# A change to a kernel

A Trainium2 kernel in raw Bass. Each change is traced through the code before it is run; then its result is given, and at the end why.

## The inputs

From the reference program:

~~~python
D_MODEL = 1024
BATCH = 1
SEQ = 512
DEPTH = 2
N_MIXERS = 4
RMS_EPS = 1e-6
LN_EPS = 1e-5
SSD_EXPAND = 2
SSD_D_INNER = SSD_EXPAND * D_MODEL
SSD_HEAD_DIM = 64
SSD_N_HEADS = SSD_D_INNER // SSD_HEAD_DIM
SSD_N_GROUPS = 8
SSD_HEADS_PER_GROUP = SSD_N_HEADS // SSD_N_GROUPS
SSD_D_STATE = 128
SSD_CONV = 4
SSD_CHUNK = 128
SSD_BC_DIM = SSD_N_GROUPS * SSD_D_STATE
SSD_CONV_DIM = SSD_D_INNER + 2 * SSD_BC_DIM
SSD_IN_DIM = SSD_D_INNER + SSD_CONV_DIM + SSD_N_HEADS
CONF_WIDTH = D_MODEL
CONF_KERNEL = 31
LRU_WIDTH = 1280
LRU_BLOCK = 256
LRU_N_BLOCKS = LRU_WIDTH // LRU_BLOCK
LRU_CONV = 4
LRU_C = 8.0
SGU_CHUNK = 128
SGU_FFN = 4 * D_MODEL
SGU_HALF = SGU_FFN // 2
SGU_GROUPS = 8
SGU_GROUP_DIM = SGU_HALF // SGU_GROUPS
FFN_HIDDEN = 2816
FFN_CONV = 3
_first_inputs = first_inputs
_narrow_inputs = first_inputs
DEPTH_2 = 1
MEM_LEN = 256
MLA_HEADS = 8
QK_NOPE = 64
QK_ROPE = 32
V_HEAD = 64
Q_LORA = 256
KV_LORA = 256
ROPE_THETA = 10000.0
Q_BLOCK = 128
S5_GROUP_CH = 16
def setup_inputs(seed=0):
    out = dict(first_inputs(seed))
    for name, value in second_inputs(seed + 1).items():
        if name != "x":
            out[name + "_2"] = value
    return out
def setup_inputs(seed=0):
    import zlib
    import numpy as np
    out = dict(_drawn_inputs(seed))
    spreads = {}
    factors = {}
    for name, (base, spread) in spreads.items():
        noise = np.random.default_rng([zlib.crc32(name.encode()), seed]).standard_normal(out[name].shape)
        drawn = base * np.exp(spread * noise) if base else spread * noise
        out[name] = __import__('jax').numpy.asarray(drawn.astype(out[name].dtype))
    for name, factor in factors.items():
        out[name] = (out[name] * factor).astype(out[name].dtype)
    return out
~~~

## The kernel

This version passes the check below. Parts that the changes do not touch are left out, as marked.

~~~python
from contextlib import ExitStack
import numpy as np
import concourse.bass as bass
from concourse import mybir
F32 = mybir.dt.float32
F32R = mybir.dt.float32r
BF16 = mybir.dt.bfloat16
I32 = mybir.dt.int32
ALU = mybir.AluOpType
ACT = mybir.ActivationFunctionType
AX = mybir.AxisListType
P = 128
T = 512
D = 1024
NK = D // P
TC = T // P
NSLOT = 2
NBANK = 4
SLOT = 8 * 512
# ... lines 20 to 30 left out
class Count:
# ... lines 32 to 38 left out
    def enter(self, i, per):
        self.s0, self.per, self.dyn = self.s, per, i * per
    def leave(self, n):
        assert self.s - self.s0 == self.per, (self.s - self.s0, self.per)
        self.s, self.dyn = self.s0 + n * self.per, 0
def at(ap, i):
    return ap[:, i, :] if isinstance(i, int) else ap[:, bass.ds(i, 1), :].squeeze(1)
def col(ap, i):
    return ap[:, i:i + 1] if isinstance(i, int) else ap[:, bass.ds(i, 1)]
# ... lines 48 to 51 left out
        self.rows, self.base, self.n = [], {}, 0
    def add(self, name, ap):
        n = ap.shape[0]
        self.base[name] = self.n
# ... lines 56 to 80 left out
def build(nc, A, out):
    ctx = ExitStack()
    with ctx:
        def sb(name, shape, dt=F32):
            return ctx.enter_context(nc.sbuf_tensor(name, shape, dt))
        def sb2(name, shape):
            with nc.sbuf_tensor(name + "_r", shape, F32R) as r:
                pass
            return sb(name, shape), r
        def sem(name):
            return ctx.enter_context(nc.semaphore(name))
# ... lines 92 to 110 left out
        ident = sb("ident", [P, P])
        ones = sb("ones", [P, P])
        tri = sb("tri", [P, P])
# ... lines 114 to 127 stand in the diff
            n = int(np.prod(shape))
            if dt == BF16:
                n = (n + 1) // 2
            a = top[0]
            top[0] += n
            assert top[0] <= ARENA, (top[0], ARENA)
            ap = arena[:, a:a + n]
            if dt != F32:
                ap = ap.bitcast(dt)
            if len(shape) == 2:
                ap = ap.rearrange("p (a b) -> p a b", b=shape[1])
            elif len(shape) == 3:
                ap = ap.rearrange("p (a b c) -> p a b c", b=shape[1], c=shape[2])
            return ap
        def carve_r(*shape):
            a = top[0]
            ap = carve(*shape)
            r = arena_r[:, a:top[0]]
            return ap, r if len(shape) == 1 else r.rearrange("p (a b) -> p a b", b=shape[1])
# ... lines 147 to 150 left out
        tp = [ctx.enter_context(nc.psum_tensor(f"tp{i}", [P, T], F32)) for i in range(NBANK)]
        mp = [ctx.enter_context(nc.psum_tensor(f"mp{i}", [P, T], F32)) for i in range(4)]
# ... lines 153 to 177 left out
        top[0] = 0
# ... lines 179 to 203 left out
        top[0] = ARENA - NSLOT * SLOT
        flat = lambda b: b[:].rearrange("p a b -> p (a b)")
# ... lines 206 to 209 left out
        top[0] = NBANK * T + 16 * T
        yhi = carve_r(16, T)
        top[0] = NBANK * T
        y_lo = carve_r(16, T)
        top[0] = NBANK * T
# ... lines 215 to 217 left out
        top[0] = NBANK * T
        ff_lo = carve_r(FFN_TILES, T)
        top[0] = NBANK * T
# ... lines 221 to 226 left out
        top[0] = NBANK * T
# ... lines 228 to 243 left out
        top[0] = second_top
# ... lines 245 to 260 left out
        top[0] = second_top
# ... lines 262 to 284 left out
        top[0] = ARENA - 4 * T
        us_hi, us_lo = carve_r(4, T), (us, us_r)
        top[0] = ARENA - NK * T
        gm_hi, gm_lo = carve_r(NK, T), (gm, gm_r)
        top[0] = NBANK * T
        memk = carve(2, D)
# ... lines 291 to 296 left out
        vx = carve(2, T)
        ox = carve(4, T)
# ... lines 299 to 326 stand in the diff
        rtmp = carve(TC * NE)
        m8 = carve(TC * 8, 8)
        gsc = carve(TC, 8)
        gmask = carve(TC, 8)
        gpair = carve(TC * 8, 8)
        geq = carve(TC * 8, 8)
# ... lines 333 to 340 stand in the diff
        ssil = [carve(T) for _ in range(2)]
        zrow = carve(D)
        top[0] = 0
        fin = [carve(D) for _ in range(4)]
        g3 = carve(D)
        b3 = carve(D)
# ... lines 347 to 349 left out
        top[0] = 0
        xtab = nc.dram_tensor("xtab", (NTOK + P, D), F32).ap()
        ytab = nc.dram_tensor("ytab", (NTOK + P, D), F32).ap()
        ALPHA = float(2.0 ** 0.25)
        MLA_SCALE = float(96 ** -0.5)
        X_SCALE = float(128 ** -0.5)
        att = [{k: sem(f"{n}_{k}") for k in ("scores", "masked", "exped", "normed", "turned", "evac", "pv", "out")}
# ... lines 357 to 361 left out
        sin_ready = sem("sin_ready")
        head_q = sem("head_q")
# ... lines 364 to 386 stand in the diff
        fin_in = sem("fin_in")
        fin_ready = sem("fin_ready")
        var_ready, rs_ready = sem("var_ready"), sem("rs_ready")
        wait_taken = sem("wait_taken")
        moe_row = sem("moe_row")
        moe_again = sem("moe_again")
        block = ctx.enter_context(nc.Block())
        GPER = {"pe": 13, "act": 15, "dve": 20}
        core = {e: sem(f"ssd_core_{e}") for e in GPER}
# ... lines 396 to 408 left out
        def _(sp):
# ... lines 410 to 481 left out
            def ffn(layer):
                up, down = A["f_up_w"][layer], A["f_down_w"][layer]
# ... lines 484 to 538 left out
            for two in range(2):
                half = slice(64 * two, 64 * two + 64)
                ld = A["s5_log_dt_2"][0].rearrange("(j two) -> two j", two=2)
                sp.dma_start(ldt[half, :], ld[two, :].partition_broadcast(64), allow_slow_non_contiguous=True).then_inc(in3, 16)
                for dst, name in ((bre, "s5_b_re_2"), (bim, "s5_b_im_2")):
                    v = A[name][0].rearrange("(j two) p h -> two p j h", two=2)
                    sp.dma_start(dst[half, :, :], v[two]).then_inc(in3, 16)
# ... lines 546 to 563 left out
            for e in done:
                sp.wait_ge(done[e], 36)
# ... lines 566 to 602 stand in the diff
                sp.wait_ge(done[e], 40)
            sp.dma_start(g3, A["ln3_g_2"][0].partition_broadcast(P)).then_inc(fin_in, 16)
# ... lines 605 to 613 left out
        def _(pool):
            ph = Count()
            chain = Count()
            def link(ins):
                chain.inc()
                ins.then_inc(pool_chain, 1)
                pool.wait_ge(pool_chain, chain.v)
            def select(m, op, base, step, ch):
                link(nc.gpsimd.memset(m[:], 0.0 if op == ALU.not_equal else 1.0))
                link(nc.gpsimd.affine_select(out=m[:], in_=m[:], compare_op=op, fill=1.0 if op == ALU.not_equal else 0.0,
                                             base=base, pattern=[[step, P]], channel_multiplier=ch))
# ... lines 625 to 635 left out
            nc.gpsimd.iota(iot, pattern=[[1, T]], base=0, channel_multiplier=0, allow_small_or_imprecise_dtypes=True)
            for _ in range(24, 37):
                phase_end(pool, "pool", ph)
            G = nc.gpsimd
# ... lines 640 to 647 stand in the diff
            for n in range(2 * TC):
                before = TOK_TILES + 2 * n if n < TC else RES_TILES + 2 * (n - TC)
# ... lines 650 to 653 left out
                G.dma_start(tab[c * P:(c + 1) * P, :], tokb[n % 2]).then_inc(tok_out, 16)
            pool.wait_ge(tok_out, 16 * (2 + 2 * TC))
            phase_end(pool, "pool", ph)
            phase_end(pool, "pool", ph)
# ... lines 658 to 663 stand in the diff
                pool.nop().then_inc(wait_taken, 1)
# ... lines 665 to 696 stand in the diff
            with pool.Else():
                pool.nop()
# ... lines 699 to 701 left out
        def _(pe):
# ... lines 703 to 850 left out
            pe.nop().then_inc(core["pe"], GPER["pe"])
# ... lines 852 to 937 left out
            def attention(s, n_items, per_head, blocks, q, k, v, o, probs, turned, before):
                for n in range(n_items + 3):
                    if n < n_items:
# ... lines 941 to 944 left out
                        nc.tensor.matmul(mp[n % 2][:, 0:nb * P], q(n), k(n, nb), start=True, stop=True).then_inc(s["scores"], 1)
                    m = n - 2
                    if 0 <= m < n_items:
# ... lines 948 to 952 left out
                        ins.then_inc(s["turned"], 1)
# ... lines 954 to 1040 left out
            ins.then_inc(rt["logits"], 1)
# ... lines 1042 to 1057 left out
            for c in range(TC):
                ins = nc.tensor.matmul(mp[2][:, 0:NE], ones[:], mask[:, c * NE:(c + 1) * NE], start=c == 0, stop=c == TC - 1)
            ins.then_inc(rt["pos"], 1)
            phase_end(pe, "pe", ph)
            def pos(x):
                return None if isinstance(x, int) and x <= 0 else x
            def wait(s, x):
                if pos(x) is not None:
                    pe.wait_ge(s, x)
            def m_idx(e, n, b):
# ... lines 1068 to 1127 stand in the diff
                with pe.Fori(0, 3) as bb:
                    with pe.Fori(0, NE) as e:
# ... lines 1130 to 1138 stand in the diff
            phase_end(pe, "pe", ph)
        @block.scalar
        def _(act):
# ... lines 1142 to 1145 left out
            chain = Count()
            def link(ins):
                chain.inc()
                ins.then_inc(act_chain, 1)
                act.wait_ge(act_chain, chain.v)
            def take(dst, func=ACT.Copy, bias=None, lo=0, hi=P, n=T, scale=1.0):
# ... lines 1152 to 1154 left out
                nc.scalar.activation(dst, b[lo:hi, 0:n], func, scale=scale, **kw).then_inc(tile_evac, 1)
# ... lines 1156 to 1162 left out
            def split_half(r, hi, a, b):
                nc.scalar.activation(hi[r][1][:, a:b], wring[r][:, a:b], ACT.Copy).then_inc(whi_ready, 1)
# ... lines 1165 to 1173 left out
            def split_x(x, hi, ks):
                for kk in ks:
                    nc.scalar.activation(hi[1][:, kk, :], x[0][:, kk, :], ACT.Copy).then_inc(xhi_ready, 1)
            def split_both(hi, k, n, x, xhi):
                r = slot_in()
                half = -(-k // 2)
# ... lines 1180 to 1203 left out
            def ssd_rows(g, js):
                for j in js:
                    nc.scalar.activation(acsm[j % 2][0:HEADS, :], acsT[0:HEADS, :], ACT.Copy,
                                         scale=col(ident[0:HEADS, :], 4 * g + j)).then_inc(core["act"], 1)
            def ssd_group(g, b, feed):
# ... lines 1209 to 1211 left out
                for ct in range(2):
# ... lines 1213 to 1215 left out
                    nc.scalar.activation(dst, src, ACT.Copy).then_inc(core["act"], 1)
                act.wait_ge(core["pe"], pe0 + 3)
                nc.scalar.activation(btk, mp[2][:].rearrange("p (c n) -> p c n", n=P), ACT.Copy).then_inc(core["act"], 1)
# ... lines 1219 to 1256 left out
            act.nop().then_inc(core["act"], GPER["act"])
            act.nop().then_inc(silu_ready, NBANK)
# ... lines 1259 to 1368 left out
            def head_take(h):
# ... lines 1370 to 1378 left out
                nc.scalar.activation(kh[b][64:96, :], kro[64:96, :], ACT.Copy).then_inc(sin_ready, 1)
            def attention(s, n_items, blocks, scale, probs, turned, nmx, rsm, after):
                for n in range(n_items + 2):
# ... lines 1382 to 1388 left out
                    if m >= 0:
                        act.wait_ge(s["turned"], m + 1)
# ... lines 1391 to 1404 left out
            act.nop().then_inc(s5_a, 1)
# ... lines 1406 to 1465 left out
            phase_end(act, "act", ph)
            layer_norm(NK, xc, uT, hT, ACT.Identity, lambda kk: pc("ln2_b", kk))
# ... lines 1468 to 1473 stand in the diff
                        if n >= 2 and half == 0:
                            act.wait_ge(tok_out, 16 * (n - 1 + 2))
                        take(tokb[n % 2][:, 512 * half:512 * half + 512])
# ... lines 1477 to 1485 left out
            phase_end(act, "act", ph)
            phase_end(act, "act", ph)
# ... lines 1488 to 1537 stand in the diff
            for c in range(TC):
                act.wait_ge(var_ready, c + 1)
# ... lines 1540 to 1542 left out
        def _(dve):
            ph = Count()
            chain = Count()
# ... lines 1546 to 1548 left out
            def link(ins):
                chain.inc()
                ins.then_inc(dve_chain, 1)
                dve.wait_ge(dve_chain, chain.v)
            slots = Count(8)
            nw, nx = Count(), Count()
            def split_half(r, hi, a, b):
                dve.wait_ge(whi_ready, nw.v + 1)
                V.tensor_tensor(wlo[r][:, a:b], wring[r][:, a:b], hi[r][1][:, a:b].bitcast(F32), ALU.subtract).then_inc(wlo_ready, 1)
# ... lines 1558 to 1563 left out
            def split_x(x, hi, ks):
                for kk in ks:
                    dve.wait_ge(xhi_ready, nx.v + 1)
                    V.tensor_tensor(x[1][:, kk, :], x[0][:, kk, :], hi[1][:, kk, :].bitcast(F32), ALU.subtract).then_inc(xlo_ready, 1)
                    nx.inc()
            def split_both(hi, k, n, x, xhi):
                r = slots.s % NSLOT
                slots.inc()
                half = -(-k // 2)
# ... lines 1573 to 1583 left out
            def layer_norm(k, src, centred, gain, n=T):
# ... lines 1585 to 1587 left out
                for kk in range(k):
                    V.tensor_tensor(centred[:, kk, :], src[:, kk, :], rinv[:, 0:n], ALU.subtract).then_inc(xc_ready, 1)
# ... lines 1590 to 1619 left out
            def ssd_group(g, b, feed):
# ... lines 1621 to 1623 left out
                V.tensor_tensor(cbm, m3, tri[:].unsqueeze(1).broadcast_to([P, TC, P]), ALU.mult).then_inc(core["dve"], 1)
# ... lines 1625 to 1664 left out
            dve.nop().then_inc(conv_ready, NBANK)
# ... lines 1666 to 1691 left out
            V.tensor_tensor(dend, mp[2][:, 0:P], acs, ALU.subtract).then_inc(dend_ready, 1)
# ... lines 1693 to 1695 left out
            dve.nop().then_inc(core["dve"], GPER["dve"])
# ... lines 1697 to 1724 left out
            def ffn(layer):
# ... lines 1726 to 1728 left out
                def pair(p, b):
# ... lines 1730 to 1739 left out
                    V.tensor_tensor(at(ffa, p), sgate[b % 2][:], acc[(2 * b + 1) % NBANK][:], ALU.mult).then_inc(glu_ready, 1)
# ... lines 1741 to 1758 left out
            dve.nop().then_inc(glu_ready, 2)
# ... lines 1760 to 1765 left out
            for j0 in range(0, NK, 2):
# ... lines 1767 to 1773 left out
                for t in range(CONF_TAPS):
                    for j in pair:
# ... lines 1776 to 1779 left out
                        else:
                            dve.wait_ge(dve_chain, chain.v - 1)
# ... lines 1782 to 1837 left out
            def attention(s, n_items, per_head, blocks, causal, scale, probs, mx, nmx, rsm, rrc, out_tile, after):
                for n in range(n_items + 1):
                    if n < n_items:
                        nb = blocks(n)
                        dve.wait_ge(s["scores"], n + 1)
                        if n >= 3:
                            dve.wait_ge(s["turned"], n - 2)
# ... lines 1845 to 1907 left out
            for dst, a, b, op in ((bda, bre, bim, ALU.subtract), (bdb, bim, bre, ALU.add)):
                link(V.tensor_tensor(btmp, b, wide(11), ALU.mult))
                link(V.tensor_tensor(y5.rearrange("p (a b) -> p a b", b=32)[:, :, 0:16], a, wide(10), ALU.mult))
                for two in range(2):
                    half = slice(64 * two, 64 * two + 64)
# ... lines 1913 to 1921 left out
            def phases(j):
# ... lines 1923 to 1929 left out
                for n, (dst, shift) in enumerate(dsts):
                    ins = V.tensor_tensor(dst, wtb[n], dst, ALU.subtract).then_inc(s5_ph, 1)
# ... lines 1932 to 1971 left out
            for m in range(NK):
# ... lines 1973 to 1980 left out
                dve.nop().then_inc(conv_ready, 1)
# ... lines 1982 to 2008 left out
            dve.wait_ge(rt["scores"], 1)
# ... lines 2010 to 2030 left out
            link(V.tensor_tensor(e8(sel), e8(sel), gm_flat.unsqueeze(2).broadcast_to([P, TC * 8, 8]), ALU.mult))
            link(V.tensor_tensor(e8(sel), e8(sel), gflat.unsqueeze(2).broadcast_to([P, TC * 8, 8]), ALU.add))
# ... lines 2033 to 2035 left out
            for c in range(TC):
                ins = V.match_replace(rtmp[:, c * NE:(c + 1) * NE], m8[:, c, :], sel[:, c * NE:(c + 1) * NE], -3e38)
            link(ins)
            link(V.tensor_tensor(mask, rtmp, sel, ALU.not_equal))
            link(V.tensor_tensor(rtmp, scr, mask, ALU.mult))
# ... lines 2041 to 2047 stand in the diff
                tiles.inc()
# ... lines 2049 to 2053 left out
                dve.nop().then_inc(conv_ready, 1)
                dve.nop().then_inc(glu_ready, 1)
            for m in range(NK):
                dve.wait_ge(tile_evac, tiles.v + 1)
                r = raw[tiles.s % NBANK][:, PAD:PAD + T]
                V.scalar_tensor_tensor(sq[:, m, :], hT[:, m, :], ALPHA, r, ALU.mult, ALU.add).then_inc(conv_ready, 1)
                tiles.inc()
                nconv.inc()
# ... lines 2062 to 2067 stand in the diff
            link(V.tensor_scalar(pflat, pflat, -1.0, None, ALU.add))
            link(V.tensor_reduce(cntf, mp[2][:, 0:NE], AX.X, ALU.max))
            link(V.tensor_copy(cnti, cntf))
            phase_end(dve, "dve", ph)
# ... lines 2072 to 2138 stand in the diff
            for c in range(TC):
                dve.wait_ge(fin_in, 16 * (3 + c))
                for half in range(2):
                    ins = V.bn_stats(bst[:, 2 * c + half, :], fin[c][:, 512 * half:512 * half + 512])
# ... lines 2143 to 2146 left out
                link(V.tensor_scalar(fin[c], fin[c], mv[:, c, 0:1], rs3[:, c:c + 1], ALU.subtract, ALU.mult))
# ... lines 2148 to 2165 left out
~~~

## The check

Each version is built for the chip and then run in the instruction-level simulator with its race detector on. The run must end, and the outputs must be finite and agree with the reference within bounds. A version can fail by a data race, a semaphore race, a deadlock, NaN or inf, wrong values, a read of memory that it has not written, or a refusal by the build. The simulator fills memory that was never written with NaN and refuses most reads of bytes that still belong to an earlier tile. The race detector takes semaphore waits and drains, with what follows from them, as order. Queue order serves between TensorE's matmuls and transposes, except in the row-tile case below; on another engine it does not order a compute instruction's write after an earlier compute instruction's read, whatever the distance. It also counts as data races, when nothing orders them, two engines on one PSUM bank and 32-partition quadrant, reads included; two matmuls from different row tiles of one tiling mode into one bank and quadrant; and two Pool instructions in which different Q7 cores both read or both write the same 16 partitions, the cores being counted from each operand's start partition. A wait on an engine's compute instruction covers its earlier compute instructions. Most reads of SBUF or PSUM bytes last written under another tensor's name are refused, padding included.

## Change 1, to the kernel above

~~~diff
--- before.py
+++ after.py
@@ -114,14 +114,14 @@
         stri = sb("stri", [P, P])
         kc = sb("kc", [P, 4])
         pcol = sb("pcol", [P, NPB * P])
-        hT = sb("hT", [P, NK, T])
+        hT, hT_r = sb2("hT", [P, NK, T])
         uT, uT_r = sb2("uT", [P, NK, T])
         sq, sq_r = sb2("sq", [P, NK, T])
         wring, wlo = zip(*[sb2(f"wring{r}", [P, SLOT]) for r in range(NSLOT)])
         raw = [sb(f"raw{r}", [P, PAD + T]) for r in range(NBANK)]
         std = sb("std", [P, T])
         rinv = sb("rinv", [P, T])
-        ARENA = 27900
+        ARENA = 28080
         arena, arena_r = sb2("arena", [P, ARENA])
         top = [0]
         def carve(*shape, dt=F32, at_=None):
@@ -299,28 +299,37 @@
         xpb = [carve(256) for _ in range(3)]
         xpt = [carve(256) for _ in range(2)]
         xsm = [carve(16) for _ in range(4)]
-        NE, CAP, NTOK = 64, P, T
+        NE, CAP, NTOK, RING = 64, P, T, 8
         CONVS = 32 + 16 + 8 + 2 * (2 * FFN_TILES + 8) + 8 + 8 + 8 + 8 + 8 + (2 + 8)
         TOK_TILES = (NPB_TILES + NK + 32 + 16 + 8 + 2 * (2 * FFN_TILES + 8) + 16 + 8 + 26 + 32 + 8 + 5 + 32 + 16 + 8
                      + NK + 10 + 8)
         RES_TILES = TOK_TILES + 8 + (4 + 8)
         top[0] = 0
         wgu = (wring[0], wring[1], flat(uT), flat(sq))
-        wdn = [carve(2, D) for _ in range(4)]
+        wgu_lo = (wlo[0], wlo[1], flat(uT_r), flat(sq_r))
+        wdn, wdn_lo = zip(*[carve_r(2 * D) for _ in range(4)])
         xe = [carve(D) for _ in range(2)]
-        xeT = [carve(NK, P) for _ in range(2)]
+        xe_hi, xe_lo = [[carve_r(NK, P)[1] for _ in range(2)] for _ in range(2)]
         ye = [carve(D) for _ in range(2)]
-        oneh = [carve(4, P) for _ in range(2)]
+        oneh = [carve_r(4, P)[1] for _ in range(2)]
         silg = carve(256)
         actE = carve(256)
-        actET = carve(2, P)
-        sidx = [carve(1, dt=I32) for _ in range(4)]
-        swt = [carve(1) for _ in range(4)]
+        act_hi, act_lo = carve_r(2, P)[1], carve_r(2, P)[1]
+        sidx = [carve(1, dt=I32) for _ in range(RING)]
+        swt = [carve(1) for _ in range(RING)]
         sidf = carve(2)
         slotrow = carve(P)
         slotcol = carve(2)
         posm = carve(TC, NE)
-        rinfo = carve(TC * NE, 3)
+        rinfo = carve_r(TC * NE, 4)[1]
+        pose = carve(TC)
+        cntf = carve(1)
+        cnti = carve(1, dt=I32)
+        moe_top = top[0]
+        wgu_hi = (flat(hT_r), carve_r(SLOT)[1])
+        wdn_hi = [carve_r(2 * D)[1] for _ in range(2)]
+        top[0] = moe_top
+        slotid = carve(TC * NE, 2)
         scr = carve(TC * NE)
         sel = carve(TC * NE)
         mask = carve(TC * NE)
@@ -333,8 +342,6 @@
         rden = carve(TC)
         rbias = carve(NE)
         wrt = carve(NK, NE)
-        cntf = carve(1)
-        cnti = carve(1, dt=I32)
         sc_c2 = carve(4 + 64)
         tokb = [carve(D) for _ in range(2)]
         sact = carve(2, T)
@@ -364,23 +371,25 @@
         s5_a, s5_b, s5_c = sem("s5_tables"), sem("s5_rotated"), sem("s5_products")
         s5_ph, s5_yd = sem("s5_phases"), sem("s5_y_done")
         s5_cat = sem("s5_params")
-        rt = {k: sem(f"router_{k}") for k in ("logits", "scores", "mask", "pos")}
+        rt = {k: sem(f"router_{k}") for k in ("logits", "scores", "weights", "weights_hi", "pos")}
         tok_out = sem("tok_out")
         wg_ready = [sem(f"wg_ready{b}") for b in range(4)]
         wd_ready = [sem(f"wd_ready{b}") for b in range(4)]
         moe = {k: sem(f"moe_{k}") for k in (
-            "onehot",
+            "pose", "onehot",
             "idx",
             "conv",
             "turned",
-            "xT",
+            "xhi", "xlo",
+            "ghi", "glo",
+            "dhi", "dlo",
             "gu",
             "silu",
             "act",
             "actturned",
-            "actT",
+            "acthi", "actlo",
             "down",
-            "y0", "y1",
+            "y",
             "scattered",
         )}
         gathered = [sem(f"gathered{b}") for b in range(2)]
@@ -566,37 +575,46 @@
             sp.dma_start(wrt, A["w_router_2"][0].rearrange("(k p) n -> p k n", p=P)).then_inc(in3, 16)
             sp.dma_start(rbias, A["router_bias_2"][0].partition_broadcast(P)).then_inc(in3, 16)
             sp.dma_start(sc_c2, A["shape_constants"]).then_inc(in3, 16)
-            def expert_weights(e, b, used=None):
-                gu = A["w_exp_gu_2"][0].rearrange("e (k p) n -> p e k n", p=P)
-                dn = A["w_exp_down_2"][0].rearrange("e (k p) n -> p e k n", p=P)
-                pick = lambda ap: ap[:, e, :, :] if isinstance(e, int) else ap[:, bass.ds(e, 1), :, :].squeeze(1)
-                gu, dn = pick(gu), pick(dn)
+            pick = lambda ap, e: ap[:, e, :, :] if isinstance(e, int) else ap[:, bass.ds(e, 1), :, :].squeeze(1)
+            def expert_gu(e, b, used=None):
+                gu = pick(A["w_exp_gu_2"][0].rearrange("e (k p) n -> p e k n", p=P), e)
                 dst = wgu[b][:, :].rearrange("p (k n) -> p k n", n=512)
                 if used is not None:
                     sp.wait_ge(moe["gu"], used)
                 for a, z in ((0, 3), (3, 6), (6, 8)):
                     sp.dma_start(dst[:, a:z, :], gu[:, a:z, :]).then_inc(wg_ready[b], 16)
+            def expert_down(e, b, used=None):
+                dn = pick(A["w_exp_down_2"][0].rearrange("e (k p) n -> p e k n", p=P), e)
                 if used is not None:
                     sp.wait_ge(moe["down"], used)
-                sp.dma_start(wdn[b], dn).then_inc(wd_ready[b], 16)
+                sp.dma_start(wdn[b].rearrange("p (k n) -> p k n", n=D), dn).then_inc(wd_ready[b], 16)
             tiles.inc(8)
             sp.wait_ge(tile_done, tiles.v)
-            expert_weights(0, 0)
-            expert_weights(1, 1)
+            for e in range(2):
+                expert_gu(e, e)
+                expert_down(e, e)
             for e in done:
                 sp.wait_ge(done[e], 37)
-            expert_weights(2, 2)
-            expert_weights(3, 3)
-            with sp.Fori(0, NE // 4 - 1) as i:
+            for e in range(2, 4):
+                expert_gu(e, e)
+                expert_down(e, e)
+            expert_gu(4, 0, 1)
+            with sp.Fori(0, NE // 4 - 2) as i:
                 for k in range(4):
-                    expert_weights(4 * i + 4 + k, k, 4 * i + 1 + k)
+                    expert_gu(4 * i + 5 + k, (k + 1) % 4, 4 * i + 2 + k)
+                    expert_down(4 * i + 4 + k, k, 4 * i + 1 + k)
+            for e in range(NE - 4, NE):
+                if e + 1 < NE:
+                    expert_gu(e + 1, (e + 1) % 4, e - 2)
+                expert_down(e, e % 4, e - 3)
             for e in done:
                 sp.wait_ge(done[e], 39)
             crowded = sp.value_load(cnti[0:1, 0:1])
             with sp.If(crowded > CAP):
                 with sp.Fori(0, 3) as bb:
                     with sp.Fori(0, NE) as e:
-                        expert_weights(e, 0, NE * bb + e + NE)
+                        expert_gu(e, 0, NE * bb + e + NE)
+                        expert_down(e, 0, NE * bb + e + NE)
             with sp.Else():
                 sp.nop()
             for e in done:
@@ -640,8 +658,8 @@
             G.iota(slotrow, pattern=[[1, P]], base=0, channel_multiplier=0, allow_small_or_imprecise_dtypes=True)
             link(G.iota(slotcol[:, 0:1], pattern=[[0, 1]], base=NTOK, channel_multiplier=1, allow_small_or_imprecise_dtypes=True))
             G.tensor_scalar(slotcol[:, 1:2], slotcol[:, 0:1], -1.0, None, ALU.mult)
-            G.iota(rinfo[:, :, 0:1], pattern=[[P, TC], [0, NE]], base=0, channel_multiplier=1, allow_small_or_imprecise_dtypes=True)
-            G.memset(rinfo[:, :, 1:2], 1.0)
+            G.iota(slotid[:, :, 0:1], pattern=[[P, TC], [0, NE]], base=0, channel_multiplier=1, allow_small_or_imprecise_dtypes=True)
+            G.memset(slotid[:, :, 1:2], 1.0)
             link(G.memset(zrow, 0.0))
             G.dma_start(xtab[NTOK:NTOK + P, :], zrow).then_inc(tok_out, 16)
             G.dma_start(ytab[NTOK:NTOK + P, :], zrow).then_inc(tok_out, 16)
@@ -658,6 +676,17 @@
             def wait(s, x):
                 if not (isinstance(x, int) and x <= 0):
                     pool.wait_ge(s, x)
+            def m_onehot(e, n, b):
+                wait(moe["idx"], n - 1)
+                wait(moe["onehot"], n)
+                pool.nop().then_inc(wait_taken, 1)
+                mine = posm[:, :, e:e + 1] if isinstance(e, int) else posm[:, :, bass.ds(e, 1)]
+                G.tensor_copy(pose.unsqueeze(2), mine).then_inc(moe["pose"], 1)
+                pool.wait_ge(moe["pose"], n + 1)
+                pool.nop().then_inc(wait_taken, 1)
+                for c in range(TC):
+                    ins = G.tensor_scalar(oneh[b][:, c, :], slotrow, pose[:, c:c + 1], None, ALU.is_equal)
+                ins.then_inc(moe["onehot"], 1)
             def m_gather(n, b, q):
                 wait(moe["conv"], n + 1)
                 wait(moe["turned"], n - 1)
@@ -665,32 +694,45 @@
                 G.indirect_dma_start(out=xe[b], out_offset=None, in_=xtab,
                                      in_offset=bass.IndirectOffsetOnAxis(ap=sidx[q], axis=0)).then_inc(gathered[b], 16)
             def m_scatter(n, b, q):
-                wait(moe["y0"], n + 1)
-                wait(moe["y1"], n + 1)
+                wait(moe["y"], n * 2 + 2)
                 wait(moe["scattered"], 16 * n)
                 pool.nop().then_inc(wait_taken, 1)
                 G.indirect_dma_start(out=ytab, out_offset=bass.IndirectOffsetOnAxis(ap=sidx[q], axis=0), in_=ye[b],
                                      in_offset=None, compute_op=ALU.add).then_inc(moe["scattered"], 16)
             def m_step(e, k):
-                if not isinstance(e, int) or e + 2 < NE:
-                    m_gather(e + 2, k % 2, (k + 2) % 4)
-                m_scatter(e, k % 2, k)
-            m_gather(0, 0, 0)
-            m_gather(1, 1, 1)
-            for e in range(4):
+                fixed = isinstance(e, int)
+                if not fixed or e + 4 < NE:
+                    m_onehot(e + 4, e + 4, k % 2)
+                if not fixed or e + 3 < NE:
+                    m_gather(e + 3, (k + 1) % 2, (k + 3) % RING)
+                if not fixed or e >= 1:
+                    m_scatter(e - 1, (k + 1) % 2, (k - 1) % RING)
+            for e in range(2):
+                m_onehot(e, e, e)
+            for e in range(2, 4):
+                m_onehot(e, e, e % 2)
+                m_gather(e - 2, e % 2, e - 2)
+            m_gather(2, 0, 2)
+            for e in range(RING):
                 m_step(e, e)
-            with pool.Fori(0, NE // 4 - 2) as i:
-                for k in range(4):
-                    m_step(4 * i + 4 + k, k)
-            for e in range(NE - 4, NE):
-                m_step(e, e % 4)
+            with pool.Fori(0, NE // RING - 2) as i:
+                for k in range(RING):
+                    m_step(RING * i + RING + k, k)
+            for e in range(NE - RING, NE):
+                m_step(e, e % RING)
+            m_scatter(NE - 1, 1, RING - 1)
             pool.wait_ge(moe["scattered"], 16 * NE)
             phase_end(pool, "pool", ph)
             crowded = pool.value_load(cnti[0:1, 0:1])
             with pool.If(crowded > CAP):
                 with pool.Fori(0, 3) as bb:
+                    G.tensor_scalar(slotrow, slotrow, float(CAP), None, ALU.add).then_inc(moe_row, 1)
+                    pool.wait_ge(moe_row, bb + 1)
+                    pool.nop().then_inc(wait_taken, 1)
                     with pool.Fori(0, NE) as e:
                         n = NE * bb + e + NE
+                        wait(moe["idx"], n)
+                        m_onehot(e, n, 0)
                         m_gather(n, 0, 0)
                         m_scatter(n, 0, 0)
                 pool.wait_ge(moe["scattered"], 16 * 4 * NE)
@@ -1068,60 +1110,65 @@
                 wait(moe["onehot"], n + 1)
                 wait(moe["conv"], n)
                 for c in range(TC):
-                    ins = nc.tensor.matmul(mp[1][:, 0:3], oneh[b][:, c, :], at(rinfo, c * NE + e), start=c == 0, stop=c == TC - 1)
+                    ins = nc.tensor.matmul(mp[1][:, 0:4], oneh[b][:, c, :], at(rinfo, c * NE + e), start=c == 0, stop=c == TC - 1)
                 ins.then_inc(moe["idx"], 1)
             def m_turn(n, b, g_value):
                 pe.wait_ge(gathered[b], g_value)
-                wait(moe["xT"], n)
+                wait(moe["xlo"], n)
                 for k in range(NK):
                     ins = nc.tensor.transpose(tp[2 + k // 4][:, (k % 4) * P:(k % 4 + 1) * P], xe[b][:, k * P:(k + 1) * P], ident[:])
                 ins.then_inc(moe["turned"], 1)
-            def m_gu(n, b, q, w_value):
-                pe.wait_ge(wg_ready[q], w_value)
-                wait(moe["xT"], n + 1)
+            def m_gu(n, b, q):
+                wait(moe["xlo"], n + 1)
                 wait(moe["act"], n - 1)
-                w = wgu[q][:, :].rearrange("p (k n) -> p k n", n=512)
+                hi, lo = [w[:, :].rearrange("p (k n) -> p k n", n=512) for w in (wgu_hi[b], wgu_lo[q])]
                 for k in range(NK):
-                    ins = nc.tensor.matmul(tp[b][:], xeT[b][:, k, :], w[:, k, :], start=k == 0, stop=k == NK - 1)
+                    if k % 2 == 0:
+                        wait(moe["glo"], n * 4 + (k // 2 + 1))
+                    nc.tensor.matmul(tp[b][:], xe_hi[b][:, k, :], hi[:, k, :], start=k == 0, stop=False)
+                    nc.tensor.matmul(tp[b][:], xe_hi[b][:, k, :], lo[:, k, :], start=False, stop=False)
+                    ins = nc.tensor.matmul(tp[b][:], xe_lo[b][:, k, :], hi[:, k, :], start=False, stop=k == NK - 1)
                 ins.then_inc(moe["gu"], 1)
             def m_actturn(n):
                 wait(moe["act"], n + 1)
-                wait(moe["actT"], n)
+                wait(moe["actlo"], n)
                 for k in range(2):
                     ins = nc.tensor.transpose(mp[0][:, k * P:(k + 1) * P], actE[:, k * P:(k + 1) * P], ident[:])
                 ins.then_inc(moe["actturned"], 1)
-            def m_down(n, q, w_value):
-                wait(moe["actT"], n + 1)
-                pe.wait_ge(wd_ready[q], w_value)
-                wait(moe["y0"], n)
-                wait(moe["y1"], n)
-                for half in range(2):
-                    for k in range(2):
-                        ins = nc.tensor.matmul(mp[2 + half][:], actET[:, k, :], wdn[q][:, k, 512 * half:512 * half + 512],
-                                               start=k == 0, stop=k == 1)
+            def m_down(n, b, q):
+                wait(moe["actlo"], n + 1)
+                wait(moe["y"], n * 2)
+                hi, lo = [w[:, :].rearrange("p (k n) -> p k n", n=D) for w in (wdn_hi[b], wdn_lo[q])]
+                for k in range(2):
+                    wait(moe["dlo"], n * 2 + (k + 1))
+                    for half in range(2):
+                        s = slice(512 * half, 512 * half + 512)
+                        nc.tensor.matmul(mp[2 + half][:], act_hi[:, k, :], hi[:, k, s], start=k == 0, stop=False)
+                        nc.tensor.matmul(mp[2 + half][:], act_hi[:, k, :], lo[:, k, s], start=False, stop=False)
+                        ins = nc.tensor.matmul(mp[2 + half][:], act_lo[:, k, :], hi[:, k, s], start=False, stop=k == 1)
                 ins.then_inc(moe["down"], 1)
             def m_step(e, k):
-                b = k % 2
-                half = (e - b) // 2 if isinstance(e, int) else None
-                turn_no = half if half is not None else (loop_i * 2 + 2 + k // 2)
-                loads = (e - k) // 4 + 1 if isinstance(e, int) else loop_i + 2
-                m_gu(e, b, k, 48 * loads)
-                if not isinstance(e, int) or e + 1 < NE:
-                    m_turn(e + 1, 1 - b, 16 * (turn_no + 1 + b))
+                fixed = isinstance(e, int)
+                turn_no = (e + 1) // 2 if fixed else loop_i * (RING // 2) + (RING // 2 + (k + 1) // 2)
+                if not fixed or e + 1 < NE:
+                    m_turn(e + 1, (k + 1) % 2, turn_no * 16 + 16)
+                if not fixed or e + 3 < NE:
+                    m_idx(e + 3, e + 3, (k + 1) % 2)
+                m_gu(e, k % 2, k % 4)
+                if not fixed or e >= 1:
+                    m_down(e - 1, (k + 1) % 2, (k - 1) % 4)
                 m_actturn(e)
-                if not isinstance(e, int) or e + 2 < NE:
-                    m_idx(e + 2, e + 2, b)
-                m_down(e, k, 16 * loads)
-            m_idx(0, 0, 0)
-            m_idx(1, 1, 1)
+            for e in range(3):
+                m_idx(e, e, e % 2)
             m_turn(0, 0, 16)
-            for e in range(4):
+            for e in range(RING):
                 m_step(e, e)
-            with pe.Fori(0, NE // 4 - 2) as loop_i:
-                for k in range(4):
-                    m_step(4 * loop_i + 4 + k, k)
-            for e in range(NE - 4, NE):
-                m_step(e, e % 4)
+            with pe.Fori(0, NE // RING - 2) as loop_i:
+                for k in range(RING):
+                    m_step(RING * loop_i + RING + k, k)
+            for e in range(NE - RING, NE):
+                m_step(e, e % RING)
+            m_down(NE - 1, 1, 3)
             phase_end(pe, "pe", ph)
             crowded = pe.value_load(cnti[0:1, 0:1])
             with pe.If(crowded > CAP):
@@ -1130,9 +1177,9 @@
                         n = NE * bb + e + NE
                         m_idx(e, n, 0)
                         m_turn(n, 0, NE * 16 * bb + 16 * e + 16 * (NE // 2 + 1))
-                        m_gu(n, 0, 0, NE * 48 * bb + 48 * e + 48 * (NE // 4 + 1))
+                        m_gu(n, 0, 0)
                         m_actturn(n)
-                        m_down(n, 0, NE * 16 * bb + 16 * e + 16 * (NE // 4 + 1))
+                        m_down(n, 0, 0)
             with pe.Else():
                 pe.nop()
             phase_end(pe, "pe", ph)
@@ -1468,6 +1515,8 @@
             phase_end(act, "act", ph)
             act.wait_ge(rt["logits"], 1)
             nc.scalar.activation(scr, mp[0][:, 0:TC * NE], ACT.Sigmoid).then_inc(rt["scores"], 1)
+            act.wait_ge(rt["weights"], 1)
+            nc.scalar.activation(rinfo[:, :, 2:3], rtmp.unsqueeze(2), ACT.Copy).then_inc(rt["weights_hi"], 1)
             def take_rows(ns):
                 for n in ns:
                     for half in range(2):
@@ -1488,50 +1537,70 @@
             def wait(s, x):
                 if not (isinstance(x, int) and x <= 0):
                     act.wait_ge(s, x)
+            def m_xhi(n, b):
+                wait(moe["turned"], n + 1)
+                wait(moe["gu"], n - 1)
+                for half in range(2):
+                    nc.scalar.activation(xe_hi[b][:, 4 * half:4 * half + 4, :],
+                                         tp[2 + half][:].rearrange("p (k n) -> p k n", n=P), ACT.Copy).then_inc(moe["xhi"], 1)
+            def m_ghi(n, b, q, w_value):
+                wait(wg_ready[q], w_value)
+                wait(moe["gu"], n - 1)
+                for c in range(4):
+                    s = slice(1024 * c, 1024 * c + 1024)
+                    nc.scalar.activation(wgu_hi[b][:, s], wgu[q][:, s], ACT.Copy).then_inc(moe["ghi"], 1)
+            def m_dhi(n, b, q, w_value):
+                wait(wd_ready[q], w_value)
+                wait(moe["down"], n - 1)
+                for c in range(2):
+                    s = slice(1024 * c, 1024 * c + 1024)
+                    nc.scalar.activation(wdn_hi[b][:, s], wdn[q][:, s], ACT.Copy).then_inc(moe["dhi"], 1)
             def m_silu(n, b):
                 wait(moe["gu"], n + 1)
                 wait(moe["act"], n)
                 nc.scalar.activation(silg, tp[b][:, 0:256], ACT.Silu).then_inc(moe["silu"], 1)
-            def m_xT(n, b):
-                wait(moe["turned"], n + 1)
-                wait(moe["gu"], n - 1)
-                for half in range(2):
-                    ins = nc.scalar.activation(xeT[b][:, 4 * half:4 * half + 4, :],
-                                               tp[2 + half][:].rearrange("p (k n) -> p k n", n=P), ACT.Copy)
-                ins.then_inc(moe["xT"], 1)
-            def m_actT(n):
+            def m_acthi(n):
                 wait(moe["actturned"], n + 1)
                 wait(moe["down"], n)
-                nc.scalar.activation(actET, mp[0][:, 0:256].rearrange("p (k n) -> p k n", n=P), ACT.Copy).then_inc(moe["actT"], 1)
-            def m_y0(n, b):
+                nc.scalar.activation(act_hi, mp[0][:, 0:256].rearrange("p (k n) -> p k n", n=P), ACT.Copy).then_inc(moe["acthi"], 1)
+            def m_y(n, b):
                 wait(moe["down"], n + 1)
                 wait(moe["scattered"], 16 * n - 16)
-                nc.scalar.activation(ye[b][:, 0:512], mp[2][:], ACT.Copy).then_inc(moe["y0"], 1)
+                for half in range(2):
+                    nc.scalar.activation(ye[b][:, 512 * half:512 * half + 512], mp[2 + half][:], ACT.Copy).then_inc(moe["y"], 1)
             def m_step(e, k):
-                b = k % 2
-                m_silu(e, b)
-                if not isinstance(e, int) or e + 1 < NE:
-                    m_xT(e + 1, 1 - b)
-                m_actT(e)
-                m_y0(e, b)
-            m_xT(0, 0)
-            for e in range(4):
+                fixed = isinstance(e, int)
+                loads = lambda j: (e + j) // 4 + 1 if fixed else i * (RING // 4) + (RING // 4 + (k + j) // 4 + 1)
+                if not fixed or e + 1 < NE:
+                    m_xhi(e + 1, (k + 1) % 2)
+                    m_ghi(e + 1, (k + 1) % 2, (k + 1) % 4, loads(1) * 48)
+                m_silu(e, k % 2)
+                m_dhi(e, k % 2, k % 4, loads(0) * 16)
+                if not fixed or e >= 1:
+                    m_y(e - 1, (k + 1) % 2)
+                m_acthi(e)
+            m_ghi(0, 0, 0, 48)
+            m_xhi(0, 0)
+            for e in range(RING):
                 m_step(e, e)
-            with act.Fori(0, NE // 4 - 2) as i:
-                for k in range(4):
-                    m_step(4 * i + 4 + k, k)
-            for e in range(NE - 4, NE):
-                m_step(e, e % 4)
+            with act.Fori(0, NE // RING - 2) as i:
+                for k in range(RING):
+                    m_step(RING * i + RING + k, k)
+            for e in range(NE - RING, NE):
+                m_step(e, e % RING)
+            m_y(NE - 1, 1)
             phase_end(act, "act", ph)
             crowded = act.value_load(cnti[0:1, 0:1])
             with act.If(crowded > CAP):
                 with act.Fori(0, 3) as bb:
                     with act.Fori(0, NE) as e:
                         n = NE * bb + e + NE
-                        m_xT(n, 0)
+                        m_ghi(n, 0, 0, NE * 48 * bb + 48 * e + 48 * (NE // 4 + 1))
+                        m_dhi(n, 0, 0, NE * 16 * bb + 16 * e + 16 * (NE // 4 + 1))
+                        m_xhi(n, 0)
                         m_silu(n, 0)
-                        m_actT(n)
-                        m_y0(n, 0)
+                        m_acthi(n)
+                        m_y(n, 0)
             with act.Else():
                 act.nop()
             phase_end(act, "act", ph)
@@ -2041,7 +2110,9 @@
             link(V.tensor_reduce(rden, c4(rtmp), AX.X, ALU.add))
             link(V.reciprocal(rden, rden))
             link(V.tensor_tensor(c4(rtmp), c4(rtmp), rden.unsqueeze(2).broadcast_to([P, TC, NE]), ALU.mult))
-            link(V.tensor_scalar(rinfo[:, :, 2:3], rtmp.unsqueeze(2), 2.5, None, ALU.mult))
+            V.tensor_scalar(rtmp, rtmp, 2.5, None, ALU.mult).then_inc(rt["weights"], 1)
+            dve.wait_ge(rt["weights_hi"], 1)
+            V.tensor_tensor(rinfo[:, :, 3:4], rtmp.unsqueeze(2), rinfo[:, :, 2:3].bitcast(F32), ALU.subtract)
             tiles.inc(8)
             for j in range(2):
                 dve.wait_ge(tile_evac, tiles.v + 2)
@@ -2062,6 +2133,7 @@
             assert nconv.s == CONVS
             tiles.inc(8)
             phase_end(dve, "dve", ph)
+            V.tensor_copy(rinfo[:, :, 0:2], slotid)
             dve.wait_ge(rt["pos"], 1)
             pflat = posm.rearrange("p c e -> p (c e)")
             link(V.scalar_tensor_tensor(pflat, mp[1][:, 0:TC * NE], 1.0, mask, ALU.add, ALU.mult))
@@ -2072,67 +2144,81 @@
             def wait(s, x):
                 if not (isinstance(x, int) and x <= 0):
                     dve.wait_ge(s, x)
-            def m_onehot(e, n, b):
-                wait(moe["idx"], n - 1)
-                for c in range(TC):
-                    ins = V.tensor_scalar(oneh[b][:, c, :], slotrow, col(pflat, c * NE + e), None, ALU.is_equal)
-                ins.then_inc(moe["onehot"], 1)
             def m_conv(n, q, again=None):
                 wait(moe["idx"], n + 1)
-                wait(moe["scattered"], 16 * n - 48)
+                wait(moe["scattered"], 16 * n - 16 * (RING - 1))
                 ins = V.tensor_scalar(sidf[:, 0:1], mp[1][:, 1:2], slotcol[:, 1:2], slotcol[:, 0:1], ALU.mult, ALU.add)
+                V.tensor_copy(sidf[:, 1:2], mp[1][:, 3:4])
                 if again is None:
+                    ins = V.tensor_copy(swt[q], mp[1][:, 2:3])
                     link(ins)
                 else:
-                    ins.then_inc(moe_again, 1)
+                    V.tensor_copy(swt[q], mp[1][:, 2:3]).then_inc(moe_again, 1)
                     dve.wait_ge(moe_again, again)
-                V.tensor_copy(swt[q], mp[1][:, 2:3])
+                V.tensor_tensor(swt[q], swt[q], sidf[:, 1:2], ALU.add)
                 V.tensor_tensor(sidx[q], sidf[:, 0:1], mp[1][:, 0:1], ALU.add).then_inc(moe["conv"], 1)
                 wait(moe["conv"], n + 1)
+            def m_xlo(n, b):
+                for half in range(2):
+                    wait(moe["xhi"], n * 2 + (half + 1))
+                    k = slice(4 * half, 4 * half + 4)
+                    ins = V.tensor_tensor(xe_lo[b][:, k, :], tp[2 + half][:].rearrange("p (k n) -> p k n", n=P),
+                                          xe_hi[b][:, k, :].bitcast(F32), ALU.subtract)
+                ins.then_inc(moe["xlo"], 1)
+            def m_glo(n, b, q):
+                for c in range(4):
+                    wait(moe["ghi"], n * 4 + (c + 1))
+                    s = slice(1024 * c, 1024 * c + 1024)
+                    V.tensor_tensor(wgu_lo[q][:, s], wgu[q][:, s], wgu_hi[b][:, s].bitcast(F32), ALU.subtract).then_inc(moe["glo"], 1)
+            def m_dlo(n, b, q):
+                for c in range(2):
+                    wait(moe["dhi"], n * 2 + (c + 1))
+                    s = slice(1024 * c, 1024 * c + 1024)
+                    V.tensor_tensor(wdn_lo[q][:, s], wdn[q][:, s], wdn_hi[b][:, s].bitcast(F32), ALU.subtract).then_inc(moe["dlo"], 1)
             def m_act(n, b, q):
                 wait(moe["silu"], n + 1)
                 wait(moe["actturned"], n)
                 V.scalar_tensor_tensor(actE, tp[b][:, 256:512], swt[q], silg, ALU.mult, ALU.mult).then_inc(moe["act"], 1)
-            def m_y1(n, b):
-                wait(moe["down"], n + 1)
-                wait(moe["scattered"], 16 * n - 16)
-                V.tensor_copy(ye[b][:, 512:1024], mp[3][:]).then_inc(moe["y1"], 1)
+            def m_actlo(n):
+                wait(moe["acthi"], n + 1)
+                V.tensor_tensor(act_lo, mp[0][:, 0:256].rearrange("p (k n) -> p k n", n=P), act_hi.bitcast(F32),
+                                ALU.subtract).then_inc(moe["actlo"], 1)
             def m_step(e, k):
                 fixed = isinstance(e, int)
+                if not fixed or e + 3 < NE:
+                    m_conv(e + 3, (k + 3) % RING)
+                if not fixed or e + 1 < NE:
+                    m_xlo(e + 1, (k + 1) % 2)
+                    m_glo(e + 1, (k + 1) % 2, (k + 1) % 4)
                 m_act(e, k % 2, k)
-                if not fixed or e + 2 < NE:
-                    m_conv(e + 2, (k + 2) % 4)
-                if not fixed or e + 3 < NE:
-                    m_onehot(e + 3, e + 3, (k + 3) % 2)
-                m_y1(e, k % 2)
-            m_onehot(0, 0, 0)
-            m_onehot(1, 1, 1)
-            m_conv(0, 0)
-            m_conv(1, 1)
-            m_onehot(2, 2, 0)
-            for e in range(4):
+                m_dlo(e, k % 2, k % 4)
+                m_actlo(e)
+            for e in range(3):
+                m_conv(e, e)
+            m_glo(0, 0, 0)
+            m_xlo(0, 0)
+            for e in range(RING):
                 m_step(e, e)
-            with dve.Fori(0, NE // 4 - 2) as i:
-                chain.enter(i, 4)
-                for k in range(4):
-                    m_step(4 * i + 4 + k, k)
-            chain.leave(NE // 4 - 2)
-            for e in range(NE - 4, NE):
-                m_step(e, e % 4)
+            with dve.Fori(0, NE // RING - 2) as i:
+                chain.enter(i, RING)
+                for k in range(RING):
+                    m_step(RING * i + RING + k, k)
+            chain.leave(NE // RING - 2)
+            for e in range(NE - RING, NE):
+                m_step(e, e % RING)
             phase_end(dve, "dve", ph)
             crowded = dve.value_load(cnti[0:1, 0:1])
             with dve.If(crowded > CAP):
                 with dve.Fori(0, 3) as bb:
-                    V.tensor_scalar(slotrow, slotrow, float(CAP), None, ALU.add).then_inc(moe_row, 1)
-                    dve.wait_ge(moe_row, bb + 1)
-                    dve.nop().then_inc(wait_taken, 1)
                     with dve.Fori(0, NE) as e:
                         n = NE * bb + e + NE
-                        m_onehot(e, n, 0)
                         dve.wait_ge(moe["scattered"], NE * 16 * bb + 16 * e + 16 * NE)
                         m_conv(n, 0, again=NE * bb + e + 1)
+                        m_glo(n, 0, 0)
+                        m_dlo(n, 0, 0)
+                        m_xlo(n, 0)
                         m_act(n, 0, 0)
-                        m_y1(n, 0)
+                        m_actlo(n)
             with dve.Else():
                 dve.nop()
             phase_end(dve, "dve", ph)
~~~

### Trace

1. Hunks in order.
 - `hT` becomes an `sb2` pair, and `ARENA` goes from 27900 to 28080.
 - The expert carve is relaid with hi/lo pairs, rings of 8, four `rinfo` columns, `pose` and `slotid`. `wgu_hi[1]`/`wdn_hi` lie over the router scratch.
 - The keys of `rt` and `moe` change.
 - SP splits its loads into `expert_gu` and `expert_down`.
 - Pool fills `slotid` and takes over `m_onehot`.
 - PE uses three matmuls per product, with `m_down` one step late.
 - ACT makes the hi parts and all of `ye`; DVE makes the lo parts.
 - The router weight is split into columns 2 and 3.

2. Does the arena hold it? `wdn` ends at 8192, `xe` 10240, the four `xe_hi/lo` 14336, `ye` 16384, `oneh` 17408. `silg`/`actE` end at 17920, `act_hi/lo` 18432, the rings 18448, `sidf` 18450, `slotrow` 18578, `slotcol` 18580, `posm` 18836, `rinfo` 19860, `pose` 19864, `cntf`/`cnti` 19866. Adding `wgu_hi[1]` 4096 and `wdn_hi` 4096 gives 28058. The other branch goes from 19866 through `slotid` 20378, `geq` 22234, `wrt` 22814, `sc_c2` 22882, `tokb` 24930, `sact` 25954 and `ssil` 26978 to `zrow` 28002. Both stay under 28080.

3. Does SBUF hold it? The arena is 112320 B, `hT/uT/sq` 49152, `wring` 32768, `raw` about 8 KiB, `std/rinv` 4096, the masks 2048: about 209000 B before `pcol` and the omitted lines. The `_r` tensors are released and reused, so they cost nothing. Growth is 720 B. The total cannot be formed because `NPB` is not printed, so this stays a small risk.

4. Does the overlay of `wgu_hi[1]` and `wdn_hi` hit live data? `slotid` is read by `V.tensor_copy(rinfo[:, :, 0:2], slotid)` and `mask` by the `pflat` instruction, both before DVE's next `phase_end`. `zrow` and `tokb` leave by DMAs that Pool waits for with `16 * (2 + 2 * TC)`. The first `m_ghi(1)` follows the phases. `cnti`, read afterwards, was moved below `moe_top`. `hT` was last read, in the printed lines, into `sq` before a phase end. Clear.

5. Names. A DMA writes `wgu[q]`, and ACT and DVE read that name. DVE rewrites the bytes as `wgu_lo[q]`, and PE reads `wgu_lo[q]`. The next DMA writes the plain name again. The same cycle holds for `arena`/`arena_r` with `wdn`. Each `_hi` buffer is written under `_r` before it is read.

6. The router weight. `rtmp * 2.5` increments `weights`; ACT waits 1, copies to column 2 and increments `weights_hi`; DVE waits and writes column 3. ACT reaches this right after `scores`, and DVE needs nothing from ACT in between, so no cycle. Columns 0 and 1 hold integers up to 511 and 1. `m_conv` adds `mp[1][:, 2:3]` and column 3, which restores the weight. `rt["mask"]` disappears; no printed line uses it.

7. SP banks. `expert_gu(4, 0, 1)` follows gu 0. Loop i=0, k=0: expert 5 to bank 1 with `gu`>=2, and down 4 to bank 0 with `down`>=1. i=13, k=3: expert 60 to bank 0 with `gu`>=57, and down 59 to bank 3 with `down`>=56. Tail e=60: expert 61 with `gu`>=58, down 60 with `down`>=57; e=63: down 63 with `down`>=60. Every wait names the previous occupant. ACT's `loads(1)` at e=8, k=0 is 3, and experts 1, 5, 9 are bank 1's three loads. At k=7 it is i*2+2+2+1 = 5 for expert 16, bank 0's fifth. Correct.

8. Pool. `m_onehot(n)` waits `idx`>=n-1, so the reader of the same `oneh` is done, and `onehot`>=n, so the readers of `pose` are done. `pose`>=n+1 orders the read after the copy. Both operands start at partition 0, so each core stays on its own 16 partitions, and Pool touches no PSUM. Gather e+3 uses `xe[(e+3)%2]` and waits `turned`>=e+2.

9. Index ring. `m_conv(n)` overwrites slot n%8 and waits 16n-112, that is n-7 scatters, so scatter n-8 is done, and behind it `act` n-8, which read `swt`. At n=8 this is 16, scatter 0. `link` stands on the last of three DVE instructions, so it covers both `sidf` writes before the in-place add. There is one link per step and eight per trip: `chain.enter(i, RING)` agrees. The final wait on `conv` covers the `swt` read by `m_act`.

10. Can the four engines and Pool block each other? PE step e: turn e+1 needs the gather from Pool step e-2. idx e+3 needs `onehot`>=e+4 from Pool step e-1 and `conv`>=e+3 from the start of DVE step e-1. gu e needs `glo`/`xlo` of DVE step e-1. down e-1 needs `actlo`>=e and `dlo` from the same step. actturn e needs act e. Pool reaches step e-1 after scatter e-3, whose `y` needs down e-3 from PE step e-2. ACT's `m_y(e-1)` needs down e-1, which PE issues before actturn e, which `m_acthi(e)` needs. Start: idx 0, 1, 2 need `conv` 0, 1, 2 and `onehot` 1, 2, 3; onehot 2 needs idx>=1. No cycle. Turn counts at e=8 give turn_no 4, wait 80, the fifth gather of bank 1. Right.

11. PSUM banks. `tp[2+half]`: DVE waits `xhi` 2n+half+1 before reading what ACT read, and PE waits `xlo`. `tp[b]`: `m_act` follows `silu`, and gu waits `act`>=n-1. `mp[0]`: `actlo` follows `acthi`, and PE waits `actlo`. `mp[2]` and `mp[3]` are read only by ACT, and PE waits `y`>=2n. The three-product groups put `start` on the first matmul only, and the two halves use separate banks, which agrees with the PSUM page of the Trainium skill: two groups open at once in the same bank and quadrant cannot both use `first_mm`.

12. SBUF reuse. `wgu_hi[b]` is rewritten after `gu`>=n-1, `wdn_hi[b]` after `down`>=n-1, `act_hi` after `down`>=n, and `act_lo` through `acthi`. Chunks of 1024 are two k of 512 in gu and one k of D in down, matching `k // 2 + 1` and `k + 1`. `ye[b]` waits `16 * n - 16`, scatter n-2.

13. Crowded branch. `m_ghi(n, 0)` waits only `gu`>=n-1 with one buffer; does that race gu n-1? The load it waits for was issued by SP after `gu`>=n, which closes it. `m_dhi` closes likewise through `down`. `m_y` is covered by DVE's wait for all earlier scatters before conv n. The `slotrow` update on Pool follows the last `conv`, hence the last onehot. The load counts start at 48*17 and 16*17, correct.

14. Operand rules. `xe_lo` and `act_lo` each take one PSUM input, and `sidx` takes one. PE operands pair F32R with F32R, each written in that dtype. Seven semaphores are added, to an unprinted total.

15. Nothing found breaks. The riskiest new access is the in-place `wgu_lo[q]` write beside ACT's read and the next load; it is closed by `wait(moe["ghi"], n * 4 + (c + 1))` and SP's wait on `gu`. What remains is the SBUF total and omitted lines. The forecast is a pass.

Verdict before the run: it passes the check (chance of passing: 83 in 100).

### Result

The version passed the check. It also gave the right result on a Trainium2 chip.

## Why change 1 passed

A near version failed with a data race:

~~~text
RaceCondition: Single-core race (core 0)
WRITE(arena) without proper synchronization with prior op READ(arena) which is Pool instruction #39, but this WRITE is only synchronized with Pool instructions through #38.
Prior Instruction I-989 :  PL TensorScalarPtr out=[dt.float32r@arena_r_set+16384:[[28080, 128], [1, 128]]] in=[dt.float32@arena_set+18450:[[28080, 128], [1, 128]], dt.float32@arena_set+19860:[[28080, 128], [1, 1]]] op0=AluOpType.is_equal reverse0=False op1=AluOpType.bypass reverse1=False apply_transpose=False is_tensor_scalar_addr=False is_scalar_tensor_tensor=False is_tensor_tensor_scan=False negate_second_output=False 
[cut]
~~~

From that version to this one:

~~~diff
--- before.py
+++ after.py
@@ -679,4 +679,6 @@
             def m_onehot(e, n, b):
                 wait(moe["idx"], n - 1)
+                wait(moe["onehot"], n)
+                pool.nop().then_inc(wait_taken, 1)
                 mine = posm[:, :, e:e + 1] if isinstance(e, int) else posm[:, :, bass.ds(e, 1)]
                 G.tensor_copy(pose.unsqueeze(2), mine).then_inc(moe["pose"], 1)
~~~

The easiest place to break is `pose`, a single four-column buffer. Every `m_onehot` rewrites it with `G.tensor_copy(pose.unsqueeze(2), mine)`, and four `G.tensor_scalar` instructions read it. The check's text states the rule: outside TensorE, queue order does not order a compute instruction's write after an earlier compute instruction's read.

`wait(moe["idx"], n - 1)` covers one-hots only through n-2, since PE's `m_idx` for n-2 needs `onehot` at n-1. For n=1 it asks for 0 and is skipped. So outside the crowded branch, where `wait(moe["idx"], n)` precedes the call, nothing but the queue stood between one-hot n-1's reads and copy n.

The near version's message shows this. The prior read takes `arena_set+19860`, one column, which is `pose[:, 0:1]`, and writes at 16384, which is `oneh[0]` with c=0. The write is synchronized only through Pool instruction #38, and the read is #39. That fits #38 being the copy behind `pool.wait_ge(moe["pose"], n + 1)`. The write is likely the next `m_onehot`'s copy, n=1 after n=0; its instruction is cut from the message.

The passing version adds `wait(moe["onehot"], n)` before the copy. That increment sits on the last of one-hot n-1's four readers, and a wait on an engine's compute instruction covers its earlier compute instructions. The crowded branch passes n from 64 up through the same function and gets the same wait.

The trace in hindsight. The forecast was right. Step 8 decided it: `onehot`>=n means the readers of `pose` are done, which is the pair the near version left open. Step 15 ranked the `wgu_lo[q]` write as the riskiest access instead; that write is also ordered.

Step 14 is false in "PE operands pair F32R with F32R": the transposes in `m_turn` and `m_actturn` take plain F32 data with `ident[:]`. The changed matmuls do pair F32R.

Recounted and right: arena ends 28058 and 28002 against 28080, 720 B growth, 58/57/60 in SP's tail, wait 80 at e=8, seven new semaphores.

Step 3 (`NPB` unprinted), the semaphore total in step 14, and steps 4 and 6 rested partly on left-out lines. The result settles that the build accepts both totals.

To carry over. When a one-buffer temporary is refilled on Pool in every call, check that a semaphore wait covers the previous call's last reader before the refill. A wait on a consumer further down may lag by one call.
